# Two-layer transformer: sparse and forgetting attention, squared-ReLU feed-forward, split fp32 products

A Trainium2 kernel in Tile, and a series of changes to it. Each change is traced through the code, then its result is given.

`trunk` records every instruction of two layers as an `Op`, and `add` gives each op its `deps` from overlapping reads and writes of the same `Buf`, with all tensor-engine writes of one PSUM tile chained in recorded order. `schedule` then simulates the tensor, vector, scalar and sync queues and builds a list that respects deps and the slots of each tag. `emit` issues that list in order. PSUM tiles are one bank of [128, 512] F32, with two slots for "acc", two for "x", three for "s" and one for "o". In attention, the compressed branch and the terms of `pv` are summed in one "o" tile, which `o_evac` splits into high and low parts in SBUF.

## The inputs

The reference program's inputs, by name, type and shape:

~~~text
x: float32 [1, 256, 1024]
w_in: float32 [2, 1024, 2848]
b_nsa_gate: float32 [2, 24]
b_forget: float32 [2, 8]
cmp_pos_k: float32 [2, 32, 64]
cmp_w1_k: float32 [2, 2048, 256]
cmp_b1_k: float32 [2, 256]
cmp_w2_k: float32 [2, 256, 64]
cmp_b2_k: float32 [2, 64]
cmp_pos_v: float32 [2, 32, 64]
cmp_w1_v: float32 [2, 2048, 256]
cmp_b1_v: float32 [2, 256]
cmp_w2_v: float32 [2, 256, 64]
cmp_b2_v: float32 [2, 64]
w_out: float32 [2, 1024, 1024]
w_up: float32 [2, 1024, 4096]
w_down: float32 [2, 4096, 1024]
g_pre_mix: float32 [2, 1024]
g_post_mix: float32 [2, 1024]
g_pre_mlp: float32 [2, 1024]
g_post_mlp: float32 [2, 1024]
~~~

## The kernel

This version passes the check below. Parts that the changes do not touch are left out, as marked.

~~~python
import collections
import heapq
from contextlib import ExitStack, contextmanager
import numpy as np
import concourse.bass as bass
import concourse.tile as tile
from concourse import mybir
F32 = mybir.dt.float32
F32R = mybir.dt.float32r
AF = mybir.ActivationFunctionType
OP = mybir.AluOpType
PSUM = bass.MemoryType.PSUM
P = 128
D = 1024
S = 256
NT = 2
DEPTH = 2
HD = 64
FF = 4096
NIN = 2848
NEG = -1e30
LASTK = 4
LANE = 0.9
PASSES = 4
LANDING = 2500.0
WAIT = 0.7
WARM = 4
ENTER, LEAVE = 90, 200
SEQ = [(2, 0), (2, 1), (2, 2), (2, 3), (3, 0), (3, 1), (3, 2), (3, 3)]
EVKEY = 1
FIRSTS = [(k, k + 1) for k in range(8)]
NFIRST = 768
UPK = 7
TOK, WBUFS, RBUFS = 6, 7, 9
LOAD_LEAD, SPLIT_LEAD = 12, 1
OPERANDS = ("whi", "wlo", "xT", "act0", "act1", "qT", "kx0", "kx1", "raw", "gain", "tok", "rl",
            "pr", "prT", "x0", "x1", "fV", "cum", "cs", "pcT", "vbig", "vS", "vW", "kstk", "kstv", "rT")
EPS = 1e-6
CHUNKS = [(512, 1024), (1024, 1312), (0, 512), (1312, 1824), (1824, 2336), (2336, 2848)]
SEGS = ((0, 128, 0), (128, 384, 1))
GELU_C = 1.5957691216057308
C_ID, C_ROPE, C_SID, C_TRI, C_MASK, C_CM, C_M01, C_SEL, C_END = np.cumsum(
    [0, 128, 64, 32, 256, 256, 32, 32, 16]).tolist()
def constants():
# ... lines 45 to 65 left out
    return c
def _regroup(ix, pattern, sizes):
    def parse(s):
        out, group = [], None
# ... lines 70 to 90 left out
class Buf:
    def __init__(self, pool, shape, dtype, name, tag, bufs, psum):
        self.pool, self.shape, self.dtype, self.name, self.tag, self.bufs = pool, shape, dtype, name, tag, bufs
        self.psum, self.real = psum, None
        self.size = int(np.prod(shape[1:]))
        self.writes, self.reads, self.ops = [], [], 0
class View:
    def __init__(self, buf, p, ix, dtype, chain=()):
        self.buf, self.p, self.ix, self.dtype, self.chain = buf, p, ix, dtype, chain
    @property
    def shape(self):
        return [self.p[1] - self.p[0]] + list(self.ix.shape)
    def _with(self, step, p=None, ix=None, dtype=None):
        return View(self.buf, p or self.p, self.ix if ix is None else ix, dtype or self.dtype, self.chain + (step,))
    def __getitem__(self, key):
        key = key if isinstance(key, tuple) else (key,)
        a, b, _ = key[0].indices(self.p[1] - self.p[0])
        return self._with(lambda ap: ap[key], (self.p[0] + a, self.p[0] + b), self.ix[key[1:]])
    def rearrange(self, pattern, **sizes):
        return self._with(lambda ap: ap.rearrange(pattern, **sizes), ix=_regroup(self.ix, pattern, sizes))
    def to_broadcast(self, shape):
        return self._with(lambda ap: ap.to_broadcast(shape), ix=np.broadcast_to(self.ix, shape[1:]))
    def bitcast(self, dtype):
        return self._with(lambda ap: ap.bitcast(dtype), dtype=dtype)
    def mask(self):
        m = np.zeros(self.buf.size, bool)
        m[self.ix.ravel()] = True
        return m
    def resolve(self):
        ap = self.buf.real
        for step in self.chain:
            ap = step(ap)
        return ap
class Op:
    __slots__ = ("engine", "name", "args", "kw", "key", "urgent", "cost", "deps", "succs", "bufs",
                 "missing", "ready", "start", "end", "tile", "rank")
class Recorder:
    def __init__(self, nc, tc):
        self.nc, self.tc = nc, tc
        self.ops, self.fifo, self.key, self.hot, self.lane, self.group = [], {}, None, False, None, None
        self.after = None
        for e in ("tensor", "vector", "scalar", "sync"):
            setattr(self, e, _Engine(self, e))
    def tile(self, pool, shape, dtype, name, tag=None, bufs=1, psum=False):
        tag = tag or name
        b = Buf(pool, shape, dtype, name, (id(pool), tag), bufs, psum)
        b.label = tag
        return View(b, (0, shape[0]), np.arange(b.size).reshape(shape[1:]), dtype)
    @contextmanager
    def stretch(self):
        self.group = []
        yield
        parts, self.group = self.group, None
        self.add("tensor", "stretch", (parts[0][1][0], parts[0][1][1], parts), {})
    def add(self, engine, name, args, kw):
        if self.group is not None:
            assert engine == "tensor"
# ... lines 148 to 163 left out
        for is_out, v in sorted(views, key=lambda x: x[0]):
# ... lines 165 to 167 left out
            def against(entries):
                for o, p, q, bank in entries:
                    if o is not op and o not in deps and (
                            (bank and engine == "tensor") or
                            (p[0] < v.p[1] and v.p[0] < p[1] and (m & q).any())):
                        deps[o] = _latency(o, op)
            against(b.writes)
            entry = (op, v.p, m, is_out and b.psum and engine == "tensor")
            if is_out:
                against(b.reads)
                b.writes = [w for w in b.writes if not (
                    w[0] in deps and v.p[0] <= w[1][0] and w[1][1] <= v.p[1] and not (w[2] & ~m).any())]
                b.writes.append(entry)
            else:
                if b.psum:
                    for o, _, _, _ in b.reads:
                        if o.engine != engine and o is not op and o not in deps:
                            deps[o] = 130.0
                b.reads.append(entry)
        op.deps = deps
        for b in op.bufs:
            if not b.ops:
                self.fifo.setdefault(b.tag, []).append(b)
            b.ops += 1
        op.succs = []
        for d in deps:
            d.succs.append(op)
        self.ops.append(op)
    def deadlines(self, out):
        due, t = {}, 0.0
        for op in out:
            if op.engine == "tensor":
                due[op], t = t, t + op.cost
        taker = {}
        for q in self.fifo.values():
            for a, b in zip(q, q[q[0].bufs:]):
                taker[a] = b
        first = {}
        for op in out:
            for b in op.bufs:
                first.setdefault(b, op)
        for op in reversed(out):
            d = due.get(op, t)
            cost = op.cost + LANDING if op.engine == "sync" else op.cost
            for x in op.succs:
                if x.deps[op] > -1e8 and x in due:
                    d = min(d, due[x] - x.deps[op] - cost)
            for b in op.bufs:
                if taker.get(b) in first and first[taker[b]] in due:
                    d = min(d, due[first[taker[b]]] - (260 if b.psum else 150) - cost)
            due[op] = d
        for op in out:
            op.rank = op.key if op.engine == "tensor" else due[op]
    def order(self):
        for op in self.ops:
            op.rank = op.key
        out = best = self.schedule()
        least = max(op.end for op in out)
        for _ in range(PASSES):
            self.deadlines(out)
            out = self.schedule()
            ends = max(op.end for op in out)
            if ends < least:
                best, least = out, ends
        return best
    def schedule(self):
        free = {tag: q[0].bufs for tag, q in self.fifo.items()}
        head = {tag: 0 for tag in self.fifo}
        left = {}
        for op in self.ops:
            op.missing, op.ready, op.start = len(op.deps), 0.0, None
            for b in op.bufs:
                left[b] = b.ops
        waiting = {e: [] for e in ("tensor", "vector", "scalar", "sync")}
        busy = dict.fromkeys(waiting, 0.0)
        bus, tiled = 0.0, (P, P)
        for op in self.ops:
            if not op.missing:
                waiting[op.engine].append(op)
        hot = {e: collections.deque(op for op in self.ops if op.urgent and op.engine == e) for e in waiting}
        def estimate(op, memo):
            if op not in memo:
                memo[op] = max(op.ready, t, busy[op.engine] if op.urgent else 0)
                if op.missing > 6 or not op.urgent or not fits(op):
                    memo[op] = 1e12
# ... lines 253 to 255 left out
            return memo[op]
        def fits(op):
            taken = {}
            for b in op.bufs:
                if b not in live:
                    n = taken.get(b.tag, 0)
                    if free[b.tag] <= n or self.fifo[b.tag][head[b.tag] + n] is not b:
                        return False
                    taken[b.tag] = n + 1
            return True
        force = False
        events = [(0.0, 0, None)]
        count, out, live = 0, [], set()
        while events:
            t, _, released = heapq.heappop(events)
            if released is not None:
                free[released] += 1
            if events and events[0][0] == t:
                continue
            for e, ops in waiting.items():
                while busy[e] <= t:
                    best = None
                    for op in ops:
                        if op.ready <= t and (best is None or (best.urgent, -best.rank) < (op.urgent, -op.rank)) and fits(op):
                            best = op
                    if best is None:
                        break
                    if not best.urgent and e != "tensor" and not force:
                        q = hot[e]
                        while q and q[0].start is not None:
                            q.popleft()
                        memo = {}
                        if any(estimate(op, memo) < t + WAIT * best.cost for op in list(q)[:4] if op.start is None and fits(op)):
                            break
                    ops.remove(best)
                    for b in best.bufs:
                        if b not in live:
                            live.add(b)
                            free[b.tag] -= 1
                            head[b.tag] += 1
                    best.start = t
                    out.append(best)
                    if e == "sync":
                        busy[e] = t + 450
                        bus = max(bus, t + 1150) + best.cost
                        best.end = bus + 900
                    else:
                        busy[e] = best.end = t + best.cost
                        if e == "tensor" and best.tile != tiled:
                            busy[e] = best.end = best.end + (tiled == (P, P)) * ENTER + (tiled != (P, P)) * LEAVE
                            tiled = best.tile
                    count += 1
                    heapq.heappush(events, (busy[e], count, None))
                    for b in best.bufs:
                        left[b] -= 1
                        if not left[b]:
                            count += 1
                            heapq.heappush(events, (best.end + (260 if b.psum else 150), count, b.tag))
                    for s in best.succs:
                        s.ready = max(s.ready, t, best.end + s.deps[best])
                        s.missing -= 1
                        if not s.missing:
                            waiting[s.engine].append(s)
                            count += 1
                            heapq.heappush(events, (s.ready, count, None))
            force = not events and len(out) < len(self.ops)
            if force:
                heapq.heappush(events, (t + 100, 0, None))
        assert len(out) == len(self.ops), (len(out), len(self.ops))
        return out
    def emit(self):
        with self.tc.manual_schedule():
            for op in self.order():
                for b in op.bufs:
                    b.real = b.real if b.real is not None else b.pool.tile(b.shape, b.dtype, name=b.name, tag=b.label, bufs=b.bufs)
# ... lines 331 to 334 left out
class _Engine:
    def __init__(self, rec, engine):
        self.rec, self.engine = rec, engine
    def __getattr__(self, name):
        return lambda *args, **kw: self.rec.add(self.engine, name, args, kw)
def _tile(op):
    up = lambda n: next(m for m in (32, 64, P) if n <= m)
    lhsT = op.args[1]
    return (P, P) if op.name == "transpose" else (up(lhsT.shape[0]), up(int(np.prod(lhsT.shape[1:]))))
def _latency(a, b):
    if a.engine == "sync":
        return 50.0
    if a.engine == b.engine == "tensor":
        return 0.0
    if a.engine == "tensor":
        return 360.0 if b.name == "tensor_tensor_reduce" else 200.0
    if b.engine == "tensor":
        return 260.0 if a.engine == "vector" else 230.0
    return 130.0 if a.engine == "vector" else 145.0
def _product(name, args, side):
    n = int(np.prod(args[0].shape[1:]))
    rounded = args[1].dtype == F32R
    if name == "transpose":
        return 85.0 if rounded else 109.0
    if side > 1:
        return n / 2.4 + 20 if rounded else n / 0.6 + (60 if n >= 256 else 11)
    return max(118.0, n / 2.4 + (14 if n > 256 else 13)) if rounded else max(220.0, n / 0.6 + 7)
def _cost(op, views):
    out = op.args[0] if op.args else op.kw["out"]
    n = int(np.prod(out.shape[1:]))
    if op.engine == "sync":
        v = views[0][1]
        return v.shape[0] * int(np.prod(v.shape[1:])) * 4 / 360.0
    if op.engine == "tensor":
        if op.name == "stretch":
            side = P // min(op.tile)
            return sum(_product(*x[:2], side) for x in op.args[2][::side])
        return _product(op.name, op.args, 1)
    if op.engine == "vector":
        if op.name == "reciprocal":
            return 60 + 6.5 * n
        if op.name == "tensor_reduce":
            n = int(np.prod(op.args[1].shape[1:]))
        fast = op.name in ("tensor_copy", "tensor_scalar", "memset") and not any(v.buf.psum for _, v in views)
        aps = sum(isinstance(v, View) for v in op.args[2:4]) if op.name == "tensor_scalar" else int(
            op.name == "scalar_tensor_tensor" and isinstance(op.args[2], View))
        return 68 + 64 * aps + n * (0.52 if fast else 1.04) + 10 * (op.name == "tensor_tensor_reduce")
    src = op.args[1]
    aps = sum(isinstance(op.kw.get(k), View) for k in ("bias", "scale", "accum_out"))
    return n / 1.2 + (55 if src.buf.psum else 92) + 93 * aps
class Weights:
    def __init__(self, nc, tile, units):
        self.nc, self.tile, self.units = nc, tile, units
        self.raw, self.marks = {}, []
    def load(self, i):
        kind, shape, src = self.units[i]
        self.raw[i] = self.tile([P] + shape, F32, name="w1" if kind == "raw" else "wraw", tag="raw", bufs=RBUFS)
        self.nc.sync.dma_start(self.raw[i], src)
    def get(self, i):
        nc, marks = self.nc, self.marks
        assert len(marks) == i
        marks.append(len(nc.ops))
        if i not in self.raw:
            nc.key = marks[max(i - LOAD_LEAD, 0)]
            self.load(i)
        kind, shape, src = self.units[i]
        raw = self.raw.pop(i)
        nc.key = None
        if kind == "raw":
            return raw
        nc.key = marks[max(i - SPLIT_LEAD, 0)]
        hi = self.tile([P] + shape, F32R, name="whi", tag="whi", bufs=WBUFS)
        lo = self.tile([P] + shape, F32R, name="wlo", tag="wlo", bufs=WBUFS)
        for j in range(shape[0]) if i < len(FIRSTS) else [slice(None)]:
            if i:
                nc.scalar.activation(hi[:, j], raw[:, j], AF.Copy)
            else:
                nc.vector.tensor_copy(hi[:, j], raw[:, j])
            nc.vector.tensor_sub(lo[:, j], raw[:, j], hi[:, j].bitcast(F32))
        nc.key = None
        return hi, lo
def body(tc, A, consts_in, out):
    with ExitStack() as ctx:
        sb = {False: ctx.enter_context(tc.tile_pool(name="ops", bufs=1))}
        sb[True] = ctx.enter_context(tc.tile_pool(name="sb", bufs=1))
        pp = ctx.enter_context(tc.tile_pool(name="pp", bufs=1, space=PSUM))
        tc.nc.scalar.preload_act_table_set("natural_log_exp_and_others")
        rec = Recorder(tc.nc, tc)
        trunk(rec, A, consts_in, out, sb, pp)
        rec.emit()
def trunk(nc, A, consts_in, out, sbp, pp):
    def tile(shape, dtype, name, tag=None, bufs=1):
        return nc.tile(sbp[(tag or name) not in OPERANDS], shape, dtype, name, tag, bufs)
    def psum(tag):
        return nc.tile(pp, [P, 512], F32, tag, tag, {"acc": 2, "x": 2, "s": 3, "o": 1}[tag], psum=True)
    def small(shape, name, bufs=2):
        return tile(shape, F32, name=name, tag=name, bufs=bufs)
    units, index = [], {}
    def add_unit(key, shape, src, kind="split"):
        index[key] = len(units)
        units.append((kind, shape, src))
    PARTS = [(0, 2), (2, 4), (4, 6), (6, 8)]
    FIRST = FIRSTS
    parts_of = lambda l, c: FIRST if (l, c) == (0, 0) else PARTS
    RIDES = {}
# ... lines 440 to 458 left out
        def up_units(fc):
            for q in range(4):
                if fc:
                    add_unit((l, "up", fc, q), [8, P], A["w_up"][l, 4 * (fc - 1) + q])
                else:
                    add_unit((l, "up", fc, q), [2, 512], wu0[:, 2 * q:2 * q + 2])
# ... lines 465 to 470 left out
    W = Weights(nc, tile, units)
    def weight(*key):
        return W.get(index[key])
    tokt = lambda name: tile([P, 512], F32, name=name, tag="tok", bufs=TOK)
    X = [tile([P, D], F32, name=f"x{t}") for t in range(NT)]
# ... lines 476 to 497 left out
    def load_rest():
        for t in range(NT):
            for n in range(2):
                nc.sync.dma_start(X[t][:, n * 512:n * 512 + 512], xin[t][:, n * 512:n * 512 + 512])
        nc.sync.dma_start(cst[:, :C_TRI], consts_in[:, :C_TRI])
# ... lines 503 to 521 left out
    def load_gains(*rows):
        g = tile([P, 2, D], F32, name="gains", tag="gain")
        for i, (name, l) in enumerate(rows):
            nc.sync.dma_start(g[:, i, :], A[name][l].partition_broadcast(P))
        return [g[:, i, :] for i in range(2)]
    def load_params(l):
        bias = small([P, 32], "bias")
        nc.sync.dma_start(bias, A["bias"][l].partition_broadcast(P))
        w2t = small([P, 560], "w2", 1)
        nc.sync.dma_start(w2t[:, :550], A["w2"][l])
        w2 = w2t[:, :512].rearrange("p (s c j d) -> p s c j d", s=2, c=2, j=2)
        return w2t[:, 512:550], bias, {"k": w2[:, 0], "v": w2[:, 1]}
    def mm3(ps, a, b, start, stop, check=True):
        for j, (u, v) in enumerate(((0, 0), (0, 1), (1, 0))):
            nc.tensor.matmul(ps, a[u], b[v], start=start and j == 0, stop=stop and j == 2,
                             skip_group_check=not check)
    def split(src, dst):
        nc.scalar.activation(dst[0], src, AF.Copy)
        nc.vector.tensor_sub(dst[1], src, dst[0].bitcast(F32))
    def rsqrt_sum(a, b, eps=EPS):
        w = small([P, 5], "rsqrt", 6)
        c, d, y, t, r = (w[:, i:i + 1] for i in range(5))
        nc.vector.tensor_scalar(c, a, eps, None, op0=OP.add)
        nc.vector.tensor_scalar(d, c, -0.5, None, op0=OP.mult)
        nc.scalar.activation(y, b, AF.Ln, bias=c)
        nc.scalar.activation(y, y, AF.Exp, scale=-0.5)
        nc.vector.tensor_scalar(t, b, -0.5, d, op0=OP.mult, op1=OP.add)
        nc.vector.scalar_tensor_tensor(t, y, t, y, op0=OP.mult, op1=OP.mult)
        nc.vector.scalar_tensor_tensor(r, t, 1.5, y, op0=OP.add, op1=OP.mult)
        return r
    def squares_of_x(t, tag):
        ssq = small([P, 2], tag + "s")
        for n in range(2):
            junk = small([P, 512], "rl")
            nc.scalar.activation(junk, X[t][:, half(n)], AF.Square, scale=1.0 / 32.0, accum_out=ssq[:, n:n + 1])
        return ssq[:, 0:1], ssq[:, 1:2]
    def new_xT():
        both = tile([P, 8, 2, S], F32R, name="xT", bufs=1)
        return [both[:, :, j, :] for j in range(2)] + [both]
    half = lambda n: slice(n * 512, n * 512 + 512)
    def to_xT(t, n, xg, xT):
        ps = psum("s")
        for k in range(4):
            nc.tensor.transpose(ps[:, k * P:k * P + P], xg[:, k * P:k * P + P], ident)
        split(ps.rearrange("p (k n) -> p k n", k=4), [y[:, 4 * n:4 * n + 4, t * P:t * P + P] for y in xT[:2]])
    def pre_gain(g_post, g_next):
        xo = []
        for t in range(NT):
            xo.append(tile([P, D], F32, name="xo", tag="qT", bufs=3))
            nc.vector.tensor_mul(xo[t], X[t], g_next)
        nc.vector.tensor_mul(g_next, g_next, g_post)
        return g_next, xo
# ... lines 574 to 576 left out
        def times(name, n, gain):
            y = tokt(name)
            nc.vector.tensor_mul(y, acc[n], gain[:, half(n)])
            return y
# ... lines 581 to 624 left out
    def first_xT(k):
        hi, lo = (y[:, k, :] for y in xT[:2])
        g = (gcol if k else gcol0)[:, k:k + 1]
        nc.scalar.activation(hi, xTk[k], AF.Copy, scale=g)
        nc.vector.scalar_tensor_tensor(lo, xTk[k], g, hi.bitcast(F32), op0=OP.mult, op1=OP.subtract)
        if k == 0:
            nc.vector.tensor_copy(gcol, gcol0)
# ... lines 632 to 635 left out
    for l in range(DEPTH):
# ... lines 637 to 645 left out
        T = {}
        oT = {}
        accs = {}
        def dup(dst, src, r):
            nc.scalar.activation(dst.rearrange("p (h j d) -> p h j d", j=2, d=HD),
                                 heads(src)[:, :, None, :].to_broadcast([P, src.shape[1] // HD, 2, HD]),
                                 AF.Copy, scale=r)
# ... lines 653 to 693 left out
        def evac5(t, ps):
            fV[t] = tile([P, 512], F32, name="fV", tag="fV", bufs=2)
            nc.scalar.activation(fV[t], ps, AF.Copy, scale=r_mix[t])
        def transpose_into(dst, src, t, eng):
# ... lines 698 to 704 left out
            else:
                nc.vector.tensor_copy(o, i)
        def k_transpose(br, src):
            ps = psum("s")
            for g in range(2):
                for t in range(NT):
                    nc.tensor.transpose(ps[:, g * S + t * P:g * S + t * P + P], src[t][:, g * P:g * P + P], ident)
            split(ps.rearrange("p (g n) -> p g n", g=2), [y[:, :, br, :] for y in kx])
        def gather_blocks(si):
# ... lines 714 to 720 left out
            for j in range(2):
                h = slice(j * HD, j * HD + HD)
                nc.scalar.activation(kst[s][h, 0:8, :, 0:15], src[h, :, :, 0:15, j], AF.Copy)
                nc.vector.tensor_copy(kst[s][h, 8:16, :, 0:15], src[h, :, :, 1:16, j])
            nc.vector.tensor_copy(kst[s][:, :, :, 15:16], par["smT"][:, 16 * si:16 * si + 16, None, None].to_broadcast([P, 16, 2, 1]))
        def hidden_part(s, q):
            if q == 0:
                T["w1"] = []
            T["w1"].append(weight(l, "w1" + s, q))
            if q == 3:
                T["hid"] = psum("o")
                with nc.stretch():
                    for i in range(16):
                        c = i % 4
                        nc.tensor.matmul(T["hid"][32 * c:32 * c + 32, :256],
                                         kst[s][:, i, :, :].rearrange("p g n -> p (g n)"), T["w1"][i // 4][:, c, :],
                                         start=i < 4, stop=i >= 12, tile_position=(0, 32 * c))
                T["hs" + s] = tile([P, 256], F32, name="hs", tag="cum")
                nc.vector.tensor_copy(T["hs" + s], T["hid"][:, :256])
        def hidden_T(s):
            si = "kv".index(s)
            pT = psum("s")
            for c in range(2):
                nc.tensor.matmul(pT[:, c * 32:c * 32 + 32], T["hs" + s][:, c * P:c * P + P],
                                 cst[:, C_SID:C_SID + 32], start=True, stop=True)
            u = small([P, 2, 32], "gu")
            pb = small([P, 2], "pb")
            pT = pT[:, :64].rearrange("p (c n) -> p c n", c=2)
            nc.vector.tensor_add(pb, pT[:, :, 15], par["smT"][:, 32 + 2 * si:34 + 2 * si])
            nc.vector.tensor_add(u, pT, pb[:, :, None].to_broadcast([P, 2, 32]))
            z = small([P, 2, 32], "gz")
            nc.vector.tensor_mul(z, u, u)
            nc.vector.tensor_scalar(z, z, 0.044715, 1.0, op0=OP.mult, op1=OP.add)
            nc.vector.tensor_mul(z, z, u)
            nc.scalar.activation(z, z, AF.Exp, scale=-GELU_C)
            T["gu" + s], T["gz" + s] = u, z
        def hidden_gelu(s):
            u, z = T["gu" + s], T["gz" + s]
            nc.vector.tensor_scalar(z, z, 1.0, None, op0=OP.add)
            nc.vector.reciprocal(z, z)
            h = small([P, 2, 32], "gh")
            nc.vector.tensor_mul(h, u, z)
            T["gh" + s] = h
        def compressed_k():
            ps = psum("s")
            for c in range(2):
                nc.tensor.matmul(ps[:, 0:32], par["w2"]["k"][:, c].rearrange("p j d -> p (j d)"), T["ghk"][:, c, :],
                                 start=c == 0, stop=c == 1)
            for j in range(2):
                hh = slice(j * HD, j * HD + HD)
                nc.vector.tensor_scalar(kbd[hh, :, j, :], ps[hh, 0:32].rearrange("p (g n) -> p g n", g=2),
                                        par["smT"][hh, 36:37], None, op0=OP.add)
        def compressed_v():
# ... lines 774 to 778 left out
            nc.vector.tensor_scalar(vt, ps[:, 0:32].rearrange("p (g n) -> p g n", g=2), par["smT"][:, 37:38], None,
                                    op0=OP.add)
            for j in range(2):
                hh = slice(j * HD, j * HD + HD)
# ... lines 783 to 785 left out
        def compressed_vT():
            ps = psum("s")
            for g in range(2):
                nc.tensor.transpose(ps[:, g * P:g * P + P].bitcast(F32R),
                                    vrep[:, g].rearrange("p a j n -> p (a j n)"), ident_r)
            T["vbig"] = tile([P, 2, P], F32R, name="vbig")
            nc.scalar.activation(T["vbig"], ps[:, :S].rearrange("p (g d) -> p g d", g=2), AF.Copy)
        b8 = lambda x: x.to_broadcast([P, NT, 8, 16])
        block_row = lambda o: b8(cst[:, o:o + 32].rearrange("p (t n) -> p t n", t=NT)[:, :, None, :])
        def compressed_scores():
            ps = psum("s")
            with nc.stretch():
              for p in range(4):
                nc.tensor.matmul(ps[32 * p:32 * p + 32, :S], kbd[:, p // 2].rearrange("p j n -> p (j n)"),
                                 T["qT"][:, p, :], start=True, stop=True, tile_position=(0, 32 * p))
            T["csT"] = small([P, S], "cs", 1)
            nc.scalar.activation(T["csT"], ps[:, :S], AF.Copy)
        def compressed_exp():
            ps = psum("s")
            for t in range(NT):
                nc.tensor.transpose(ps[:, t * P:t * P + P], T["csT"][:, t * P:t * P + P], ident)
            s = small([P, NT, 8, 16], "cs", 1)
            nc.vector.tensor_add(s, ps[:, :S].rearrange("p (t h n) -> p t h n", t=NT, h=8), block_row(C_CM))
            mx = small([P, NT, 8], "cmx", 1)
            nc.vector.tensor_reduce(mx, s, axis=mybir.AxisListType.X, op=OP.max)
            nc.vector.tensor_sub(s, s, b8(mx[:, :, :, None]))
            nc.scalar.activation(s, s, AF.Exp, scale=0.125)
            T["cs"] = s
        def compressed_scale():
            s = T["cs"]
            sm = small([P, NT, 8], "csm", 1)
            nc.vector.tensor_reduce(sm, s, axis=mybir.AxisListType.X, op=OP.add)
            nc.vector.reciprocal(sm, sm)
            nc.vector.tensor_mul(sm, sm, gates.rearrange("p t (h b) -> p t h b", b=3)[:, :, :, 0])
            nc.vector.tensor_mul(s, s, block_row(C_M01))
            nc.vector.tensor_mul(s, s, b8(sm[:, :, :, None]))
            T["pcs"] = [tile([P, 4, 4, 32], F32R, name="pcs", tag="tok", bufs=TOK) for _ in range(NT)]
            for t in range(NT):
                x = s[:, t].rearrange("p (a j) n -> p a (j n)", j=2)[:, :, None, :].to_broadcast([P, 4, 2, 32])
                hi, lo = (T["pcs"][t].rearrange("p a (c b) n -> p a b c n", c=2)[:, :, b] for b in range(2))
                nc.scalar.activation(hi, x, AF.Copy)
                nc.vector.tensor_sub(lo, x, hi.bitcast(F32))
        def compressed_T():
            T["pcT"] = []
            for g in range(2):
                ps = psum("s")
                for a in range(2):
                    for t in range(NT):
                        nc.tensor.transpose(ps[:, a * S + t * P:a * S + t * P + P].bitcast(F32R),
                                            T["pcs"][t][:, 2 * g + a].rearrange("p b n -> p (b n)"), ident_r)
                T["pcT"].append(tile([P, 512], F32R, name="pcT", tag="tok", bufs=TOK))
                nc.scalar.activation(T["pcT"][g], ps, AF.Copy)
        def forget_sums():
# ... lines 839 to 848 left out
            T["cum"] = cum
        def in_chunk(c, evac, by_token=False):
            n = CHUNKS[c][1] - CHUNKS[c][0]
            parts = parts_of(l, c)
# ... lines 853 to 855 left out
            def piece(t, k, hi, lo, k0):
                if k == 0:
                    ps[t] = psum("o" if by_token and t == 0 else "x" if c in (0, 2) else "acc")
                mm3(ps[t][:, :n], [y[:, k, t * P:t * P + P] for y in xT[:2]], (hi[:, k - k0, :], lo[:, k - k0, :]),
                    k == 0, k == 7)
# ... lines 861 to 906 left out
        def row_scales():
            ps = psum("s")
            for t in range(NT):
                nc.tensor.matmul(ps[:, t * P:t * P + P], r_mix[t].to_broadcast([P, P]), ident, start=t == 0, stop=t == 1,
                                 skip_group_check=True)
            T["r"] = small([P, S], "rT", 1)
            nc.scalar.activation(T["r"], ps[:, :S], AF.Copy)
# ... lines 914 to 925 left out
            def part(name, gen):
                yield from gen
                done.add(name)
# ... lines 929 to 938 left out
        def step():
            lane, nc.lane = nc.lane, None
            r = next(st_gen, "end")
            nc.lane = lane
            return r
        def fill(n):
            for _ in range(n):
                if step() in ("wait", "end"):
                    return
        def fill_to(name):
            while name not in done:
                assert step() not in ("wait", "end")
        def fox_scores(pair):
            ps = [psum("s") for _ in range(2)]
            rows = [slice(par * HD, par * HD + HD) for par in range(2)]
# ... lines 954 to 973 left out
        def scores(e):
# ... lines 975 to 992 left out
            return p, st
        def scale(e, p, st):
            kind, pair, par, br = e[:4]
            nc.vector.reciprocal(st[:, 2:4], st[:, 2:4])
# ... lines 997 to 1003 left out
        def probs_T(p, eng, e):
            ps = psum("s")
            for a in (0, 128, 256):
                nc.tensor.transpose(ps[:, a:a + P], p[:, a:a + P], ident)
            kind, pair, par, br = e
            if kind == "nsa" and pair % 2:
                if br == 1:
                    T["prX"] = tile([P, 4, S], F32, name="prX", tag=f"act{par}", bufs=2).rearrange("p b n -> p (b n)")
                pT = T["prX"][:, (br - 1) * 384:br * 384]
            else:
                pT = small([P, 384], "prT", 6)
            if eng:
                nc.scalar.activation(pT, ps[:, :384], AF.Copy)
            else:
                nc.vector.tensor_copy(pT, ps[:, :384])
            return pT
        def pv(o, pairs, alone):
            with nc.stretch():
                for q, terms in enumerate(pairs):
                    for i, (pT, V, cols) in enumerate(terms):
                        for kb in range(2):
                            for par in range(2):
                                h = slice(par * HD, par * HD + HD)
                                c = cols[par]
                                if kb == 0:
                                    nc.tensor.matmul(o[h, q * S:q * S + S], V[0][:, c:c + HD], pT[par][:, 0:S],
                                                     start=alone and q == 0 and i == 0, stop=False, skip_group_check=True)
                                else:
                                    nc.tensor.matmul(o[h, q * S + P:q * S + S], V[1][:, c:c + HD], pT[par][:, S:S + P],
                                                     start=False, stop=i == len(terms) - 1,
                                                     skip_group_check=True)
        def o_evac(o, kind, pair):
            if (kind, 0) not in oT:
                for j in range(2):
                    oT[kind, j] = tile([P, 4, S], F32R, name="oT", tag=f"act{j}", bufs=2)
            split(o.rearrange("p (b n) -> p b n", b=2), [oT[kind, j][:, pair - 1:pair + 1, :] for j in range(2)])
            for x in (pair - 1, pair):
                done.add(("o", x + (0 if kind == "nsa" else 4)))
        if first:
            for n, _ in enumerate(in_chunk(0, evac0)):
                if n == 11:
                    nc.after = nc.ops[-1]
                    par.update(zip(("smT", "bias", "w2"), load_params(0)))
                    nc.sync.dma_start(cst[:, C_TRI:], consts_in[:, C_TRI:])
                    nc.after = None
                    for t in range(NT):
# ... lines 1050 to 1075 left out
        def q_transpose(t, n):
# ... lines 1077 to 1082 left out
            if n:
                nc.scalar.activation(o, i, AF.Copy)
            else:
                nc.vector.tensor_copy(o, i)
# ... lines 1087 to 1089 left out
        fill(1)
        hidden_T("k")
        for t in range(NT):
            transpose_into(T["qT"], q_tok[t], t, t)
        hidden_gelu("k")
        fill(1)
        compressed_k()
        flat = [("nsa", pair, par, br) for pair in range(4) for par in range(2) for br in (1, 2)]
        flat += [("fox", pair, par, 0) for pair in range(4) for par in range(2)]
        side = {0: compressed_scores, 1: compressed_exp, 2: compressed_scale, 3: compressed_T,
                4: lambda: (fill_to("c3"), hidden_T("v")), 5: lambda: hidden_gelu("v"),
                6: compressed_v, 7: compressed_vT, 8: forget_sums, 14: lambda: fill_to("c4"), 17: lambda: fill_to("c5")}
        st = {}
        pTs = {}
        o = None
        nc.lane = len(nc.ops)
        for i in range(len(flat) + 4):
            if 0 <= i - 1 < len(flat):
                scale(flat[i - 1], *st[i - 1])
            if i < len(flat):
                st[i] = scores(flat[i])
                if i == 15:
                    done.add("nsa")
                    g_post, g_pre2 = load_gains(("g_post_mix", l), ("g_pre_mlp", l))
            fill(1)
            if i in side:
                side[i]()
                fill(1)
            if 0 <= i - 2 < len(flat):
                pTs[flat[i - 2]] = probs_T(st.pop(i - 2)[0], i % 2, flat[i - 2])
            fill(1)
            j = i - 3
            if 0 <= j < len(flat) and flat[j][2] == 1 and flat[j][3] != 1:
                kind, pair, par, br = flat[j]
                if pair % 2:
                    o = psum("o")
                    if br:
                        nc.tensor.matmul(o, T["vbig"][:, pair // 2], T["pcT"][pair // 2], start=True, stop=False,
                                         skip_group_check=True)
                    cols = lambda q: [(q // 2) * HD] * 2 if br else [2 * q * HD, 2 * q * HD + HD]
                    pv(o, [[([pTs.pop((kind, q, x, b)) for x in range(2)], (fV, vS, vW)[b], cols(q))
                            for b in ((1, 2) if br else (0,))] for q in (pair - 1, pair)], not br)
                    o_evac(o, kind, pair)
            if i >= 12 or i % 2:
                fill(1)
        nc.lane = None
        for k in range(LASTK):
            fill_to(("out", k))
        pre = pre_gain(g_post, g_pre2)
        wl = [weight(l, "out", k) for k in range(LASTK, 8)]
        xT = new_xT()
        def out_last(t, n):
            for k in range(LASTK, 8):
                hi, lo = wl[k - LASTK]
                mm3(accs[t, n], [oT["fox", j][:, k % 4, t * P:t * P + P] for j in range(2)],
                    (hi[:, 0, half(n)], lo[:, 0, half(n)]), False, k == 7)
        def urgent(gen):
            nc.hot = True
            next(gen)
            nc.hot = False
# ... lines 1150 to 1162 left out
        def row_factors():
            for t in range(NT):
                a, b = squares_of_x(t, "rp")
                x = small([P, 2], "epsr", 4)
                nc.vector.scalar_tensor_tensor(x[:, 0:1], a, EPS, b, op0=OP.add, op1=OP.add)
                nc.vector.scalar_tensor_tensor(x[:, 1:2], x[:, 0:1], EPS, x[:, 0:1], op0=OP.mult, op1=OP.mult)
                epss.append(x[:, 1:2])
# ... lines 1170 to 1199 left out
            def products(t, ps, k0, k1):
                for k in range(k0, k1):
                    if ws[k // 2] is None:
                        ws[k // 2] = weight(l, "up", 0, k // 2)
                    w = ws[k // 2]
                    mm3(ps, [y[:, k, t * P:t * P + P] for y in xT[:2]], [y[:, k % 2, :] for y in w], k == 0, k == 7)
            def square(t, ps):
                rl = small([P, 512], "rl")
                nc.scalar.activation(rl, ps, AF.Relu)
                h2[t] = tokt("h2")
                nc.vector.scalar_tensor_tensor(h2[t], ps, 0.0, rl, op0=OP.max, op1=OP.mult)
            def turn(t):
                ps = psum("s")
                for b in range(4):
                    nc.tensor.transpose(ps[:, b * P:b * P + P], h2[t][:, b * P:b * P + P], ident)
                split(ps.rearrange("p (b n) -> p b n", b=4), [y[:, :, t * P:t * P + P] for y in a])
# ... lines 1216 to 1236 left out
            def down(t, n, k, w):
                if fc == 0 and k == 0:
                    ys[t, n] = psum("x" if t == 0 else "acc")
                mm3(ys[t, n], [act[j][:, k, t * P:t * P + P] for j in range(2)],
                    (w[0][:, 0, half(n)], w[1][:, 0, half(n)]), fc == 0 and k == 0, fc == 7 and k == 3)
# ... lines 1242 to 1267 left out
_BIG = ["x", "w_in", "cmp_w1_k", "cmp_w1_v", "w_out", "w_up", "w_down",
# ... lines 1269 to 1293 left out
def kernel(**inputs):
# ... lines 1295 to 1298 left out
    for name, a in layouts({k: np.asarray(v) for k, v in inputs.items()}).items():
        arrays[f"in_{name}_dram"] = a
        aps[name] = nc.dram_tensor(f"in_{name}_dram", a.shape, F32, kind="ExternalInput").ap()
    out = nc.dram_tensor("out_0_dram", (1, S, D), F32, kind="ExternalOutput").ap()
# ... lines 1303 to 1307 left out
~~~

## The check

Each version is built for the chip and then run in the instruction-level simulator with its race detector on. The run must end, and the outputs must be finite and agree with the reference within bounds. A version can fail by a data race (a PSUM bank conflict among them), a semaphore race, a deadlock, NaN or inf, wrong values, a read of memory that it has not written, or a refusal by the build. The simulator fills memory that was never written with NaN and refuses most reads of bytes that still belong to an earlier tile. Tile gives a tile its slot at its first write; tiles of one tag take their slots in the order in which the code first writes them, while other ready work may be reordered; a deadlock over slots is found when the kernel is built.

## Change 1, to the kernel above

~~~diff
--- before.py
+++ after.py
@@ -1017,7 +1017,7 @@
             else:
                 nc.vector.tensor_copy(pT, ps[:, :384])
             return pT
-        def pv(o, pairs, alone):
+        def pv(o, pairs, last):
             with nc.stretch():
                 for q, terms in enumerate(pairs):
                     for i, (pT, V, cols) in enumerate(terms):
@@ -1027,10 +1027,10 @@
                                 c = cols[par]
                                 if kb == 0:
                                     nc.tensor.matmul(o[h, q * S:q * S + S], V[0][:, c:c + HD], pT[par][:, 0:S],
-                                                     start=alone and q == 0 and i == 0, stop=False, skip_group_check=True)
+                                                     start=q == 0 and i == 0, stop=False, skip_group_check=True)
                                 else:
                                     nc.tensor.matmul(o[h, q * S + P:q * S + S], V[1][:, c:c + HD], pT[par][:, S:S + P],
-                                                     start=False, stop=i == len(terms) - 1,
+                                                     start=False, stop=last and i == len(terms) - 1,
                                                      skip_group_check=True)
         def o_evac(o, kind, pair):
             if (kind, 0) not in oT:
~~~

The change replaces pv's alone argument with last, so pv's first matmul always carries start and its later matmuls carry stop only when last is true. Two things are to be checked: whether the product of T["vbig"] and T["pcT"] is part of the sum that o_evac reads from o, and whether o's accumulation is complete before that read when last is false.

For an "nsa" pair `br` is 2. The matmul of `T["vbig"]` and `T["pcT"][pair // 2]` fills 128 partitions and 512 columns of `o` with `start=True`, and `pv` follows. Its two matmuls with q 0, i 0, kb 0 now carry start too: par 0 on partitions 0 to 63, par 1 on 64 to 127, both on columns 0 to 255.

The Trainium skill's PSUM page says that such a matmul clears the written bits of the whole 2 KiB bank on the quadrants it writes. `o` is one bank, and the two halves cover all four quadrants. Columns 0 to 255 are overwritten at once. Columns 256 to 511 now have clear bits, so the q 1 matmuls with i 0 and kb 0 overwrite them although their start is False. The product is gone from every element.

With `last` False no matmul of the group carries stop, but that page says the flag has no effect. `o_evac` is recorded after `pv` and depends on its writes through `against(b.writes)`. It reads a finished sum without the compressed branch, so the output values are wrong.

Verdict: it gives wrong values.

Result: the version gave wrong values.

~~~text
output 0 (1, 256, 1024): relative error 5.025e-01 (under 2e-2 is asked for); farthest at (0, 42, 215): 3.351123332977295 for -3.2395389080047607
~~~

## Change 2, to the kernel above

~~~diff
--- before.py
+++ after.py
@@ -221,15 +221,11 @@
     def order(self):
         for op in self.ops:
             op.rank = op.key
-        out = best = self.schedule()
-        least = max(op.end for op in out)
+        out = self.schedule()
         for _ in range(PASSES):
             self.deadlines(out)
             out = self.schedule()
-            ends = max(op.end for op in out)
-            if ends < least:
-                best, least = out, ends
-        return best
+        return out
     def schedule(self):
         free = {tag: q[0].bufs for tag, q in self.fifo.items()}
         head = {tag: 0 for tag in self.fifo}
~~~

The change makes order return the schedule of its final pass instead of the shortest schedule seen over all passes. Two things are to be checked: whether every list that schedule returns places each op after all its deps, and whether the order emitted from the last pass first writes the tiles of each tag in fifo order with a slot free.

An op enters `waiting` only when `op.missing` is 0. That count begins at `len(op.deps)` and falls only after `out.append(best)` has placed a dep. Rank merely picks among ops that are already there, by `(best.urgent, -best.rank) < (op.urgent, -op.rank)`. Every list therefore holds each op after all its deps, including the chained matmuls of one PSUM tile (`bank and engine == "tensor"`).

For a tile not yet in `live`, `fits` refuses an op when `free[b.tag] <= n` or when the tile is not at `head[b.tag] + n` of its fifo. `free` falls at a tile's first op and rises by an event that is pushed only when `left[b]` reaches 0, after the tile's last op is in `out`. With one "o" slot, the next "o" tile's first op stands behind the last op of the one before it.

The removed lines only compared `op.end` and kept the shortest list in `best`; `self.deadlines(out)` was always given the newest list, whichever list `best` held. The five calls of `schedule` get the same ranks as in the kernel above, so the fifth also passes its `assert`. `emit` walks a list whose waits all point backwards.

Verdict: it passes the check.

Result: the version passed the check.

## Change 3, to the kernel above

~~~diff
--- before.py
+++ after.py
@@ -1123,12 +1123,12 @@
                 kind, pair, par, br = flat[j]
                 if pair % 2:
                     o = psum("o")
-                    if br:
-                        nc.tensor.matmul(o, T["vbig"][:, pair // 2], T["pcT"][pair // 2], start=True, stop=False,
-                                         skip_group_check=True)
                     cols = lambda q: [(q // 2) * HD] * 2 if br else [2 * q * HD, 2 * q * HD + HD]
                     pv(o, [[([pTs.pop((kind, q, x, b)) for x in range(2)], (fV, vS, vW)[b], cols(q))
                             for b in ((1, 2) if br else (0,))] for q in (pair - 1, pair)], not br)
+                    if br:
+                        nc.tensor.matmul(o, T["vbig"][:, pair // 2], T["pcT"][pair // 2], start=False, stop=True,
+                                         skip_group_check=True)
                     o_evac(o, kind, pair)
             if i >= 12 or i % 2:
                 fill(1)
~~~

The change moves the matmul of T["vbig"] and T["pcT"] from before pv to after it, with start=False and stop=True. Two things are to be checked: whether the first matmul into o of each "nsa" pair clears what earlier users of that bank left, and whether pv has written every element of o to which the moved matmul adds.

`pv` is called with `not br` as `alone`, which is False for an "nsa" pair, so `start=alone and q == 0 and i == 0` is False in all its matmuls. The moved matmul has `start=False` as well, so nothing in the group clears the bank. The tag "o" has one slot, so every "o" tile lies in the same bank.

An earlier holder is `T["hid"]`: 16 matmuls wrote columns 0 to 255 on all 128 partitions, and a `piece` tile of tag "o" writes at least 288 columns. The Trainium skill's PSUM page says matmul writes set the written bits, and vector or scalar accesses do not clear them. The first `pv` matmul, into columns 0 to 255 of partitions 0 to 63, finds bits set and adds to what is there. That reads bytes of the earlier "o" tile, which the simulator refuses; a chip would add stale sums.

Over q 0 and 1 and both `par` halves, the kb 0 matmuls cover all 128 partitions and 512 columns. The moved matmul would therefore meet only written elements, but the refusal comes before it.

Verdict: it reads memory that it has not written, or goes out of bounds.

Result: the version read memory that it had not written, or went out of bounds.

~~~text
RuntimeError: Attempt to read data for psum tensor o_1225 (id: 57) accessed memory that's potentially conflicting with
  - o_822 (line 330, 
~~~
